# A change to a kernel

A Trainium2 kernel in Tile. Each change is traced through the code before it is run; then its result is given, and at the end why.

## The inputs

From the reference program:

~~~python
D_MODEL = 1024
BATCH = 1
SEQ = 1024
DEPTH = 2
HEAD_DIM = 64
A_WIDTH = D_MODEL // 2
A_HEADS = A_WIDTH // HEAD_DIM
CHUNK = 128
B_WIDTH = D_MODEL // 2
CONV_WIDTH = 31
IN_WIDTH = 2 * A_WIDTH + 2 * B_WIDTH
ATTN_HEADS = D_MODEL // HEAD_DIM
DILATED_PATTERNS = ((128, 1), (512, 4), (2048, 16))
BLOCK = 128
ROPE_THETA = 10000.0
D_FF = 2816
FFN_CONV_WIDTH = 3
EPS = 1e-6
NEG = -1e30
kernel_name = 'hybrid_gmlp_conformer_dilated_attn_block'
_drawn_inputs = setup_inputs
def setup_inputs(seed: int = 0) -> dict:
    key = jax.random.key(seed)
    keys = iter(jax.random.split(key, 32))
    n_even = (DEPTH + 1) // 2
    n_odd = DEPTH // 2
    f32 = jnp.float32
    def nrm(shape, scale):
        return jax.random.normal(next(keys), shape, f32) * scale
    def gain(shape):
        return 1.0 + nrm(shape, 0.02)
    return {
        'x': nrm((BATCH, SEQ, D_MODEL), 1.0),
        'even_norm_g': gain((n_even, D_MODEL)),
        'even_w_in': nrm((n_even, D_MODEL, IN_WIDTH), D_MODEL ** -0.5),
        'even_b_in': nrm((n_even, IN_WIDTH), 0.02),
        'even_v_ln_g': gain((n_even, A_WIDTH)),
        'even_v_ln_b': nrm((n_even, A_WIDTH), 0.02),
        'even_w_s': nrm((n_even, A_HEADS, CHUNK, CHUNK), CHUNK ** -0.5),
        'even_b_s': gain((n_even, A_HEADS, CHUNK)),
        'even_conv_w': nrm((n_even, CONV_WIDTH, B_WIDTH), CONV_WIDTH ** -0.5),
        'even_conv_b': nrm((n_even, B_WIDTH), 0.02),
        'even_conv_ln_g': gain((n_even, B_WIDTH)),
        'even_conv_ln_b': nrm((n_even, B_WIDTH), 0.02),
        'even_w_out': nrm((n_even, A_WIDTH + B_WIDTH, D_MODEL), (A_WIDTH + B_WIDTH) ** -0.5),
        'odd_norm_g': gain((n_odd, D_MODEL)),
        'odd_w_qkv': nrm((n_odd, D_MODEL, 3 * D_MODEL), D_MODEL ** -0.5),
        'odd_w_o': nrm((n_odd, D_MODEL, D_MODEL), D_MODEL ** -0.5),
        'ffn_norm_g': gain((DEPTH, D_MODEL)),
        'ffn_w_up': nrm((DEPTH, D_MODEL, 2 * D_FF), D_MODEL ** -0.5),
        'ffn_conv_w': nrm((DEPTH, FFN_CONV_WIDTH, 2 * D_FF), FFN_CONV_WIDTH ** -0.5),
        'ffn_conv_b': nrm((DEPTH, 2 * D_FF), 0.02),
        'ffn_w_down': nrm((DEPTH, D_FF, D_MODEL), D_FF ** -0.5),
        'final_norm_g': gain((D_MODEL,)),
    }
def setup_inputs(seed=0):
    import zlib
    import numpy as np
    out = dict(_drawn_inputs(seed))
    spreads = {}
    factors = {'even_norm_g': 3.247,
     'even_b_in': 3.333,
     'even_v_ln_g': 8.0,
     'even_v_ln_b': 8.0,
     'even_b_s': 6.438,
     'even_conv_b': 3.103,
     'even_conv_ln_g': 5.223,
     'even_conv_ln_b': 6.072,
     'odd_norm_g': 8.0,
     'ffn_norm_g': 3.229,
     'ffn_conv_b': 3.214,
     'final_norm_g': 2.74}
    for name, (base, spread) in spreads.items():
        noise = np.random.default_rng([zlib.crc32(name.encode()), seed]).standard_normal(out[name].shape)
        drawn = base * np.exp(spread * noise) if base else spread * noise
        out[name] = jnp.asarray(drawn.astype(out[name].dtype))
    for name, factor in factors.items():
        out[name] = (out[name] * factor).astype(out[name].dtype)
    return out
~~~

## The kernel

This version passes the check below. Parts that the changes do not touch are left out, as marked.

~~~python
from collections import deque
from contextlib import ExitStack
import numpy as np
import concourse.bass as bass
import concourse.tile as tile
from concourse import mybir
from concourse.masks import make_identity
from concourse._compat import with_exitstack
F32 = mybir.dt.float32
F32R = mybir.dt.float32r
AF = mybir.ActivationFunctionType
ALU = mybir.AluOpType
P = 128
D = 1024
S = 1024
NT = S // P
KT = D // P
HALF = 512
DEPTH = 2
AW = 512
NC4 = AW // P
A_HEADS = 8
CONV_W = 31
HD = 64
D_FF = 2816
NPAIR = D_FF // P
EPS = 1e-6
NEG = -1e30
O_GROUPS = ((0, 1), (2, 3, 4), (5, 6, 7))
DMA_TAPS = (6, 10, 9, 7)
PE_TAPS = 12
PE_TAPS_AT = 2
DIAG_AT = 12
DMA_PACE = 3
DMA_STEPS = 8
NORM_POOL = 6
N_EXTRA = 4
N_EXTRA2 = 2
V_LAG = 9
V_LOW = 2
MIX_LAG = 8
W_AT = 6
W_DELAY = 6
U_AHEAD = 16
U_NEXT = 2
V_SLACK = 2.5
QKV_ORDER = (("v", 0), ("v", 1), ("kq", 0), ("kq", 1), ("kq", 2), ("kq", 3),
             ("kq", 4), ("kq", 5), ("kq", 6), ("kq", 7), ("v", 2), ("v", 3))
# ... lines 49 to 54 stand in the diff
LATE_FIRST = 6
O_RATES = (0.25, 0.25, 0.3, 0.3, 0.3, 0.4, 0.4, 0.4)
H_TILES = 14
S_TILES = 23
NKP = NPAIR // 2
D_TAIL = 6
RAMP_AT = 56
W_SUMS_FROM = 4
W_SUMS_UP = 9
W_SUMS_AT = 20
START_AT = 8
N_PLAIN = 2
class Ticker:
    def __init__(self):
        self.t = 0
        self.due = {}
        self.hooks = []
    def after(self, n, fn, late=0):
        self.due.setdefault(self.t + n, []).append((late, len(self.due), fn))
    def tick(self, n=1):
        for _ in range(n):
            self.t += 1
            for _, _, fn in sorted(self.due.pop(self.t, []), key=lambda e: e[0]):
                fn()
            for h in self.hooks:
                h()
    def until(self, cond):
        guard = 0
        while not cond():
            self.tick()
            guard += 1
            assert guard < 10000
    def drain(self):
        while self.due:
            self.tick()
class Meter:
    def __init__(self, eng, fixed, per_elem):
        self.eng, self.fixed, self.per_elem = eng, fixed, per_elem
        self.backlog = 0.0
    def __getattr__(self, name):
        fn = getattr(self.eng, name)
        def call(*args, **kw):
            dst = kw["out"] if "out" in kw else args[name == "bn_stats"]
            n = 1
            for d in dst.shape[1:]:
                n *= d
            self.backlog += self.fixed + self.per_elem * n
            return fn(*args, **kw)
        return call
    def step(self, us):
        self.backlog = max(0.0, self.backlog - us)
@with_exitstack
def block_kernel(ctx, tc, io, out):
    nc = tc.nc
    ctx.enter_context(tc.manual_schedule())
    tk = Ticker()
    vec = Meter(nc.vector, 0.12, 1.06e-3)
    pool = Meter(nc.gpsimd, 0.12, 2.25e-3)
    tk.hooks.append(lambda: (vec.step(1.28), pool.step(1.3)))
    after, tick = tk.after, tk.tick
    cpool = ctx.enter_context(tc.tile_pool(name="cpool", bufs=1))
    smpool = ctx.enter_context(tc.tile_pool(name="smpool", bufs=6))
    hpool = ctx.enter_context(tc.tile_pool(name="hpool", bufs=H_TILES))
    spool = ctx.enter_context(tc.tile_pool(name="spool", bufs=S_TILES))
    pspool = ctx.enter_context(
        tc.tile_pool(name="pspool", bufs=8, space=bass.MemoryType.PSUM))
    dpool = ctx.enter_context(
        tc.tile_pool(name="dpool", bufs=1, space=bass.MemoryType.DRAM))
    uid = [0]
    def nm(base):
        uid[0] += 1
        return f"{base}_{uid[0]}"
    def stile(shape=(P, D), dt=F32, name="s"):
        return spool.tile(list(shape), dt, tag="s", name=nm(name))
    def bank(name="ps"):
        return pspool.tile([P, HALF], F32, tag="ps", name=nm(name))
    def htile(shape=(P, 2, D), dt=F32R, name="h"):
        return hpool.tile(list(shape), dt, tag="h", name=nm(name))
    def hpair(shape, name):
        t = htile([P, 2, int(np.prod(shape[1:]))], name=name)
# ... lines 135 to 150 left out
    def lo_of(lo, src, hi, eng=None):
        (eng or vec).tensor_tensor(lo, src, f32v(hi), op=ALU.subtract)
    def split(src, hi, lo, eng=None):
        hi_of(hi, src)
        lo_of(lo, src, hi, eng)
    class Weights:
        def __init__(self, groups):
            self.items = [s for g in groups for s in g]
            self.sizes = [len(g) for g in groups]
            self.gi = 0
# ... lines 161 to 165 left out
        def fetch(self):
            if self.nf < len(self.items):
                raw = stile(name="wr")
                nc.sync.dma_start(raw, self.items[self.nf])
                self.nf += 1
                self.raws.append(raw)
        def split_next(self, now=False):
            if not self.raws:
                self.fetch()
# ... lines 175 to 177 left out
            hi, lo = hpair([P, D], "w")
            hi_of(hi, raw)
            def low():
                lo_of(lo, raw, hi, self.lo_eng)
                self.fetch()
# ... lines 183 to 186 left out
            self.parts.append((hi, lo))
        def take(self, spread, delay=0):
            n = self.sizes[self.gi]
            self.gi += 1
# ... lines 191 to 193 left out
            if self.gi < len(self.sizes):
                left = self.sizes[self.gi] - len(self.parts)
# ... lines 196 to 224 left out
    class Normed:
# ... lines 226 to 234 left out
        def at(self, t):
            def pick(k, cs=slice(0, HALF)):
                hi, lo = self.block(t, k // 4)
                return hi[:, k % 4, cs], lo[:, k % 4, cs]
# ... lines 239 to 263 left out
    def norm_tile(i, x_t, gb, hT, on_pool, start=False, more=0):
# ... lines 265 to 271 left out
        def d():
            st["ps"] = []
            for b in range(2):
                ps = bank("psn")
                for k in range(4):
                    ks = slice((4 * b + k) * P, (4 * b + k + 1) * P)
                    nc.tensor.transpose(ps[:, k * P:(k + 1) * P], st["xn"][:, ks], ident)
                st["ps"].append(ps)
        def e():
            c0 = (i % 4) * P
            src = st["ps"]
            if hT.raw is not None:
                hT.raw[i] = r = stile([P, 2, HALF], name="xr")
                for b, ps in enumerate(src):
# ... lines 286 to 289 left out
            for b, ps in enumerate(src):
# ... lines 291 to 306 left out
    def first_half(hT, ws, outs):
        for q in range(2):
            x = hT.wait_tile(2 * q + 1)
            cs = slice(q * 256, q * 256 + 256)
            for n, (wh, wl) in enumerate(ws):
                whv = wh.rearrange("p (k c) -> p k c", k=KT)
                wlv = wl.rearrange("p (k c) -> p k c", k=KT)
                if q == 0:
                    outs[(n, 0)] = bank("psu")
                for k in range(KT):
                    mm3(outs[(n, 0)][:, cs], (whv[:, k, :], wlv[:, k, :]),
                        x(k, cs), k == 0, k == KT - 1)
                    if k % 4 == 3:
                        yield
    def up_units(hT, ws, outs, done=None, early=False, halves=(0, 1)):
# ... lines 322 to 325 left out
        for t in halves[1:] if early else halves:
            x = hT.wait(t)
            for n, (wh, wl) in enumerate(ws):
                whv = wh.rearrange("p (k c) -> p k c", k=KT)
                wlv = wl.rearrange("p (k c) -> p k c", k=KT)
                ps = bank("psu")
                outs[(n, t)] = ps
                for k in range(KT):
                    mm3(ps, (whv[:, k, :], wlv[:, k, :]), x(k), k == 0, k == KT - 1)
                    if k == KT - 1 and done is not None:
# ... lines 336 to 338 left out
    def drive(gen):
        for _ in gen:
            tick()
    def down_units(acts, ws, xs, then=None, to=None, tiles=range(NT)):
        to = to or xs
# ... lines 344 to 361 left out
    def tok_view(hi, lo):
        return (lambda i: hi[:, i * P:(i + 1) * P], lambda i: lo[:, i * P:(i + 1) * P])
    def mix(x_src, hT, then, late):
# ... lines 365 to 370 left out
        def diagonals():
            pe["d"] = []
            for m0 in range(0, PE_TAPS, KT):
                n = min(KT, PE_TAPS - m0)
# ... lines 375 to 382 left out
        def pe_taps():
            hh, hl = pe["h"]
            for t in range(2):
                ps = bank("psk")
                for m in range(PE_TAPS):
# ... lines 388 to 391 left out
                    for n, (d, h) in enumerate(((dh, hh), (dh, hl), (dl, hh))):
# ... lines 393 to 396 left out
                    if m % 2 == 1:
                        tick()
# ... lines 399 to 401 left out
        def queue_conv(c, h):
# ... lines 403 to 447 left out
            todo = [lambda j=j: dve_tap(j) for j in taps[n:]]
            if c < NC4 - 1:
                conv_todo.extend(todo)
            else:
                pe["taps"] = todo
# ... lines 453 to 531 left out
        for i in range(NT):
# ... lines 533 to 537 left out
            for k in range(KT):
                wh, wl = ws[k // 2]
                sl = slice((k % 2) * AW, (k % 2 + 1) * AW)
                mm3(ps, x(k, cs), (wh[:, sl], wl[:, sl]), k == 0, k == KT - 1)
                if k % 2 == 1:
                    if k == KT - 1:
                        v_chain(i, ps)
                    tick()
# ... lines 546 to 685 left out
        for ks in ((0, 1), (2, 3)):
            tk.until(lambda: all(k in yas for k in ks))
            down_group([yas[k] for k in ks], weights.take(4), xs)
# ... lines 689 to 750 left out
    def up_phase(n_pairs, src, consumer, each=lambda j: None):
        raws = {}
        first = [[] for _ in range(N_PLAIN)]
        def fetch(j):
            if j < n_pairs:
                raws[j] = (stile(name="wr"), stile(name="wr"))
                for n, w in enumerate(src(j)):
                    nc.sync.dma_start(raws[j][n], w)
        def view(part):
            return part.rearrange("p (k c) -> p k c", k=4)
        def first_part(j):
            hi, lo = stile(dt=F32R, name="wh"), stile(dt=F32R, name="wl")
            raw = raws[j][len(first[j])]
            hi_of(hi, raw)
            after(1, lambda: lo_of(lo, raw, hi))
            first[j].append((hi, lo))
        def start():
            fetch(0)
            after(START_AT, lambda: first_part(0))
            after(START_AT + 2, lambda: first_part(0))
            after(START_AT + 4, lambda: fetch(1))
# ... lines 772 to 776 left out
        def split_s(src, shape=(P, 2, HALF)):
            hi, lo = stile(shape, F32R, name="wh"), stile(shape, F32R, name="wl")
            hi_of(hi, src)
            after(1, lambda: lo_of(lo, src, hi))
            return hi, lo
# ... lines 782 to 812 left out
        def product(ps, a, b, first, last):
            (ah, al), (bh, bl) = a, b
            ah, al = view(ah), view(al)
            for k in range(4):
# ... lines 817 to 822 left out
                if k % 2 == 1:
                    tick()
# ... lines 825 to 833 left out
        def t_parts(i, m):
            if m not in T:
                T[m] = operand(f"t{m}")
            hi, lo = T[m]
            c = slice(i * P, (i + 1) * P)
            v = sums[i][m].rearrange("p (k t) -> p k t", k=4)
            split(v, hi[:, :, c], lo[:, :, c], pool if m == 4 else None)
# ... lines 841 to 883 left out
        def run(hT):
# ... lines 885 to 887 left out
            after(10, lambda: fetch(2))
# ... lines 889 to 894 left out
            for j in range(N_PLAIN):
                gens.append(plain(j, hT))
                for _ in range(8):
                    next(gens[j])
                    tick()
# ... lines 900 to 902 left out
            for n, m in enumerate((2, 1, 3, 4)):
# ... lines 904 to 906 left out
            after(12, lambda: fetch(3))
            for gen in gens:
                drive(gen)
            for j in range(N_PLAIN, n_pairs):
                plan(j + 1, 14)
                after(4, lambda j=j: fetch(j + 2))
# ... lines 913 to 968 left out
    def ffn_down(l, acts, x_src, tails, then, late):
# ... lines 970 to 976 left out
        steps = [(q, n) for q in range(7) for n in range(NKP)]
        todo_f, todo_p = deque(steps), deque(steps)
        def part(q, n):
            raw = raws.pop((q, n)).rearrange("p z c -> p (z c)")
            if (q, n) in steps[-2:]:
                hi, lo = stile(dt=F32R, name="abh"), stile(dt=F32R, name="abl")
            else:
                hi, lo = hpair([P, D], "ab")
            hi_of(hi, raw)
            after(1, lambda: lo_of(lo, raw, hi))
            ops[(q, n)] = (hi, lo)
        def ahead(n_f, n_p, done):
            while todo_f and len(steps) - len(todo_f) < done + n_f:
                q, n = todo_f.popleft()
                raws[(q, n)] = acts.load(*prods[q][:2], n)
            while todo_p and len(steps) - len(todo_p) < done + n_p:
# ... lines 993 to 1000 left out
        side.update({(1, 2 + 3 * i): (last_sums, W_SUMS_UP + i)
                     for i in range(NKP - W_SUMS_UP)})
        def one(q, n, i, ps, first, last):
            hi, lo = ops[(q, n)]
            c = slice(i * P, (i + 1) * P)
            for k, (a, b) in enumerate(((hi, hi), (hi, lo), (lo, hi))):
# ... lines 1007 to 1019 left out
        for q, (_, _, name, new, blocks) in enumerate(prods):
# ... lines 1021 to 1027 left out
            for m, (n, i) in enumerate(order):
# ... lines 1029 to 1042 left out
                if m % 2 == 1:
                    tick()
# ... lines 1045 to 1053 left out
    class Attention:
        def __init__(self):
            def dram(name, shape):
                return dpool.tile(list(shape), F32, tag=name, name=name)
            self.k, self.q, self.v = (dram(z + "_dram", [KT, 2, P, S]) for z in "kqv")
            self.l_dram = dram("l_dram", [KT, 16, P])
            self.o_dram = dram("o_dram", [KT, P, S])
            self.sets = {}
            self.late_ready = False
            def src(j):
                kind, n = QKV_ORDER[j]
                ms = (KT + n, n) if kind == "kq" else (2 * KT + 2 * n, 2 * KT + 2 * n + 1)
# ... lines 1066 to 1081 left out
        def late_weights(self):
            self.late_w = []
            def one(src):
                raw = stile(name="wr")
                nc.sync.dma_start(raw, src)
                def parts():
                    hi, lo = stile(dt=F32R, name="wh"), stile(dt=F32R, name="wl")
                    hi_of(hi, raw)
                    after(1, lambda: lo_of(lo, raw, hi))
                    self.late_w.append((hi, lo))
                after(4, parts)
            for n, w in enumerate(self.src(len(QKV_ORDER) - 1)):
                after(1 + 2 * n, lambda w=w: one(w))
        def late_block(self):
            raw = htile([P, 4, HALF], F32, "hr")
            nc.sync.dma_start(raw, self.hT.keep.rearrange("i p c -> p i c"))
            def parts():
                hi, lo = self.hT.blocks[(1, 0)] = operand("hT")
                v = raw.rearrange("p i (k t) -> p k i t", k=4)
                hv, lv = (z.rearrange("p k (i t) -> p k i t", i=4) for z in (hi, lo))
# ... lines 1102 to 1133 left out
        def rotate(self, raw, dst):
# ... lines 1135 to 1149 left out
            def lo():
# ... lines 1151 to 1160 left out
            after(9, lo)
# ... lines 1162 to 1183 left out
        def load_set(self, hp):
            if hp >= KT:
# ... lines 1186 to 1205 left out
        def run(self, x_dram, then, late):
# ... lines 1207 to 1242 left out
            JORDER = (3, 2, 0, 1)
            steps = [(hp, e, j, g) for hp in range(KT) for e in range(2) for j in JORDER
                     for g in range(j + 1)]
            s_at = {}
            for head in range(2 * KT):
# ... lines 1248 to 1262 left out
            diag = deque()
            def diag_tiles():
                for _ in range(VLAG):
                    tt = stile([P, 2, HALF], F32R, name="ttd")
                    pool.memset(f32v(tt[:, :, 0:P]), 0.0)
                    diag.append(tt)
            tts = {}
            pos = {}
            outs_o = {}
            def turn(hp, e, j, g):
                pa, pb = ptiles[(hp, e, j)]
                last = 2 * j + 1
                pt = bank("ppt")
                if g == j:
                    tt = diag[0]
                    diag.rotate(-1)
                else:
                    tt = stile([P, 2, HALF], F32R, name="tt")
                tts[(hp, e, j, g)] = tt
                c = 0
                for n, kb in enumerate(key_order(j, g)):
                    ks = slice(kb * P, (kb + 1) * P)
                    if kb == last:
                        c = P
                    else:
                        nc.tensor.transpose(pt[:, 256 * n:256 * n + P], pa[:, ks], ident)
                    nc.tensor.transpose(pt[:, 256 * n + P:256 * n + 256], pb[:, ks], ident)
                after(1, lambda: hi_of(tt[:, 0, c:], pt[:, c:]))
                after(3, lambda: lo_of(tt[:, 1, c:], pt[:, c:], tt[:, 0, c:]))
            def key_order(j, g):
                return (2 * g + 1, 2 * g) if g == j else (2 * g, 2 * g + 1)
            def value(hp, e, j, g):
                v2 = sets[hp][2][:, e]
                half = j // 2
                new = j in (3, 0) and g == 0
                if new:
                    pos[0] = bank("po")
                po = pos[0]
                c = slice((j % 2) * 256, (j % 2) * 256 + 256)
                tt = tts.pop((hp, e, j, g))
                last = 2 * j + 1
                for n, kb in enumerate(key_order(j, g)):
                    for z in range(2):
                        nc.tensor.matmul(po[:, c], v2[:, kb, :],
                                         tt[:, z, 256 * n:256 * n + 256],
                                         start=(g == 0 and n == 0 and z == 0),
                                         stop=(g == j and n == 1 and z == 1))
                if j in (2, 1) and g == j:
                    if hp not in outs_o:
                        outs_o[hp] = [stile(name="o") for _ in range(2)]
                    def ev():
                        for z in range(2):
                            o = outs_o[hp][z][e * HD:(e + 1) * HD,
                                              half * HALF:(half + 1) * HALF]
                            nc.scalar.copy(o, po[z * HD:(z + 1) * HD, :])
                        if e == 1 and j == 1:
                            finish_pair(hp)
                    after(1, ev)
            def finish_pair(hp):
                o, o2 = outs_o.pop(hp)
                eng = vec if hp == KT - 1 else pool
                ls = lsum[hp]
                st = {}
                def a():
                    vec.reciprocal(ls, ls)
                    eng.tensor_tensor(o, o, o2, op=ALU.add)
                def b():
                    st["ps"] = bank("psl")
                    nc.tensor.transpose(st["ps"][0:16, 0:P], ls, ident)
                def c():
                    st["row"] = smpool.tile([16, P], F32, tag="lrow", name=nm("lrow"), bufs=1)
                    nc.scalar.copy(st["row"], st["ps"][0:16, 0:P])
                    nc.sync.dma_start(l_dram[hp], st["row"])
                def d():
                    st["r"] = r = stile(name="r")
                    for e in range(2):
                        src = l_dram[hp, 8 * e:8 * e + 8, :].rearrange("a b -> (a b)")
                        nc.sync.dma_start(r[e * HD:(e + 1) * HD, :], src.partition_broadcast(HD))
                def f():
                    eng.tensor_tensor(o, o, st["r"], op=ALU.mult)
# ... lines 1343 to 1349 stand in the diff
                after(4, b)
                after(5, c)
                after(6, d)
                after(13, f)
            o_acts, w_o = {}, {}
            def o_split(hp, o):
                oh, ol = hpair([P, S], "o")
                split(o, oh, ol, pool if hp < KT - 1 else None)
                after(3 if hp < KT - 1 else 1,
                      lambda: o_acts.update({hp: tok_view(oh, ol)}))
            def fetch(hp, w):
                t = stile(name="wr" if w else "ot")
                nc.sync.dma_start(t, io["w_o"][hp * P:(hp + 1) * P, :] if w else o_dram[hp])
                def parts():
                    if not w:
                        o_split(hp, t)
                        return
# ... lines 1367 to 1379 stand in the diff
                xs[i] = stile(name="x")
                nc.sync.dma_start(xs[i], x_dram[i * P:(i + 1) * P, :])
            def units():
                yield from self.late_units()
                for n, ks in enumerate(O_GROUPS[:-1]):
                    while not ready(ks):
                        yield "wait"
                    xs = {}
                    for i in range(2):
                        x_load(xs, i)
                    def store(i, xs=xs):
                        nc.sync.dma_start(x_dram[i * P:(i + 1) * P, :], xs.pop(i))
                    for i in range(NT):
                        if i + 2 < NT:
# ... lines 1394 to 1400 stand in the diff
                state["want"] += n
                while state["done"] < state["want"] and not state["end"]:
                    got = next(fill, "end")
                    if got == "end":
                        state["end"] = True
                    elif got == "wait":
                        state["want"] = state["done"]
                        break
                    state["done"] += 1
            diag_tiles()
            while self.tails:
                self.tails.popleft()()
            self.late_block()
            for _ in range(LATE_FIRST):
                feed(1)
                tick()
            for gi in range(-LEAD, 0):
                for a in s_at.get(gi, ()):
                    do_scores(*a)
                feed(1)
# ... lines 1421 to 1426 stand in the diff
                    do_scores(*a)
                feed(O_RATES[hp] / 2)
                tick()
                turn(*step)
                feed(O_RATES[hp] / 2)
                if gi >= VLAG:
                    value(*steps[gi - VLAG])
                tick()
            for step in steps[-VLAG:]:
                feed(1)
                tick(2)
                value(*step)
            while not state["end"]:
                feed(1)
                tick()
            xn = {}
            for i in range(3):
                x_load(xn, i)
            ks = O_GROUPS[-1]
            n = len(ks) - 1
            tk.until(lambda: ready(ks[:n]))
            banks = [(i, t) for i in range(NT) for t in range(2)]
            ps = {}
            def part(b, js):
                i, t = b
                sl = slice(t * HALF, (t + 1) * HALF)
                if b not in ps:
                    ps[b] = bank("psd")
# ... lines 1455 to 1461 stand in the diff
            late()
            f = then(xn)
            for m, b in enumerate(banks):
                i, t = b
                if t == 0 and i + 3 < NT:
                    x_load(xn, i + 3)
                part(b, (n,) if m < O_OPEN else range(n + 1))
                def add(b=b):
                    x = xn[b[0]][:, b[1] * HALF:(b[1] + 1) * HALF]
# ... lines 1471 to 1477 stand in the diff
    def mix_groups():
        w_in = [io["w_in"][m].rearrange("p k c -> p (k c)") for m in range(16)]
        g = [[w_in[8 + c], w_in[12 + c]] for c in range(NC4)]
        g += [[io["w_v"][k] for k in range(4)]]
        g += [[w_in[c]] for c in range(NC4)]
        return g + [rows(io["w_out"], ks) for ks in ((0, 1), (2, 3), (4, 5, 6, 7))]
    gain_row = {"mix": 0, "attn": 1, "ffn0": 2, "ffn1": 3}
    x_drams = {ph: dpool.tile([S, D], F32, tag=f"x_{ph}", name=f"x_{ph}")
               for ph in ("ffn0", "attn", "ffn1")}
    def norm_into(ph):
        gb = load_gain(gain_row[ph])
        hT = Normed(True, dpool.tile([4, P, HALF], F32, tag="keep", name="keep")
                    if ph == "attn" else None)
        def then(xs):
            def f(i):
                norm_tile(i, xs[i], gb, hT, i < NORM_POOL, more=2 * (ph == "ffn1"))
                nc.sync.dma_start(x_drams[ph][i * P:(i + 1) * P, :], xs[i])
            return f
        return hT, then
    def final(xs):
        gb = load_gain(4)
        st = {}
        def square(i, h):
            if i not in st:
                st[i] = stile(name="xn"), smpool.tile([P, 8], F32, tag="smf",
                                                      name=nm("smf"), bufs=8)
            xn, sm = st[i]
            sl = slice(h * HALF, (h + 1) * HALF)
            nc.scalar.activation(xn[:, sl], xs[i][:, sl], AF.Square,
                                 accum_out=sm[:, 5 * h:5 * h + 1])
            if h:
                vec.tensor_scalar(sm[:, 6:7], sm[:, 5:6], 1.0 / D, EPS,
                                  op0=ALU.mult, op1=ALU.add)
        def f(i):
            xn, sm = st[i]
            x_t = xs[i]
            def mean():
                vec.scalar_tensor_tensor(sm[:, 1:2], sm[:, 0:1], 1.0 / D, sm[:, 6:7],
                                         op0=ALU.mult, op1=ALU.add)
                inv_sqrt_seed(sm, col(1), col(2))
            def fin():
                inv_sqrt_newton(sm, col(1), col(2), col(3), col(4))
                for t in range(2):
                    sl = slice(t * HALF, (t + 1) * HALF)
                    vec.scalar_tensor_tensor(xn[:, sl], x_t[:, sl], sm[:, 4:5], gb[:, sl],
                                             op0=ALU.mult, op1=ALU.mult)
                    nc.sync.dma_start(out[i * P:(i + 1) * P, sl], xn[:, sl])
            square(i, 0)
            after(1, mean, 1)
            after(2, fin, 1)
        f.early = square
        return f
    weights = Weights(mix_groups())
    hT = Normed()
    xs = []
    for i in range(NT):
        xt = stile(name="x0")
        nc.sync.dma_start(xt, io["x"][i * P:(i + 1) * P, :])
        xs.append(xt)
        if i == 0:
            gb = load_gain(gain_row["mix"])
        if i == 3:
            weights.fetch()
            weights.fetch()
    b_in = param("b_in", [P, 16])
    cw = param("cw", [P, NC4, CONV_W])
    cb = param("cb", [P, NC4])
    clng = param("clng", [P, NC4])
    clnb = param("clnb", [P, NC4])
    bs = param("bs", [P, A_HEADS])
    for i in range(NT):
        after(i + 1 + (i >= 4), lambda i=i: norm_tile(i, xs[i], gb, hT, False, True))
    weights.lo_eng = pool
    for n in range(2):
        after(W_AT + n, lambda: weights.split_next(True), n)
    tk.until(lambda: hT.done[0] >= 2 and len(weights.parts) == 2)
    weights.lo_eng = None
    class Next:
        def __init__(self, ph):
            self.ph = ph
# ... lines 1558 to 1594 left out
def layout(i):
# ... lines 1596 to 1604 left out
    a = {
# ... lines 1606 to 1621 left out
        "w_o": i["odd_w_o"][0],
# ... lines 1623 to 1628 left out
def kernel(**inputs):
# ... lines 1630 to 1632 left out
    named.update(shape_constants())
# ... lines 1634 to 1645 left out
~~~

## The check

Each version is built for the chip and then run in the instruction-level simulator with its race detector on. The run must end, and the outputs must be finite and agree with the reference within bounds. A version can fail by a data race, a semaphore race, a deadlock, NaN or inf, wrong values, a read of memory that it has not written, or a refusal by the build. The simulator fills memory that was never written with NaN and refuses most reads of bytes that still belong to an earlier tile. Tile gives a tile its slot at its first write; tiles of one tag take their slots in the order in which the code first writes them, while other ready work may be reordered; a deadlock over slots is found when the kernel is built. The race detector takes semaphore waits and drains, with what follows from them, as order. Queue order serves between TensorE's matmuls and transposes, except in the row-tile case below; on another engine it does not order a compute instruction's write after an earlier compute instruction's read, whatever the distance. It also counts as data races, when nothing orders them, two engines on one PSUM bank and 32-partition quadrant, reads included; two matmuls from different row tiles of one tiling mode into one bank and quadrant; and two Pool instructions in which different Q7 cores both read or both write the same 16 partitions, the cores being counted from each operand's start partition. A wait on an engine's compute instruction covers its earlier compute instructions. Most reads of SBUF or PSUM bytes last written under another tensor's name are refused, padding included.

## Change 1, to the kernel above

~~~diff
--- before.py
+++ after.py
@@ -49,6 +49,8 @@
 LEAD = 7
 VLAG = 4
 SET_AT = 11
+O_PACE = 4
+O_LAST_AT = 12
 O_OPEN = 6
 S_STEPS = ((3, 0, 0), (3, 1, 1), (2, 0, 4), (2, 1, 5), (0, 0, 7), (0, 1, 8), (1, 0, 8), (1, 1, 9))
 LATE_SPLIT = 6
@@ -1343,7 +1345,7 @@
                     if hp < KT - 1:
                         nc.sync.dma_start(o_dram[hp], o)
                         if hp == O_GROUPS[0][-1]:
-                            after(4, lambda: group(0))
+                            after(4, lambda: group(O_GROUPS[0]))
                     else:
                         o_split(hp, o)
                 after(1, a)
@@ -1367,13 +1369,11 @@
                     hi, lo = hpair([P, D], "w")
                     hi_of(hi, t)
                     after(1, lambda: lo_of(lo, t, hi))
-                    w_o[hp] = (hi, lo)
+                    after(2, lambda: w_o.update({hp: (hi, lo)}))
                 after(6, parts)
-            def group(n, pace=3):
-                todo = [(k, w) for k in O_GROUPS[n] for w in (True, False)
-                        if w or k < KT - 1]
-                for m, (k, w) in enumerate(todo):
-                    after(1 + pace * m, lambda k=k, w=w: fetch(k, w))
+            def group(ks):
+                for m, (k, w) in enumerate((k, w) for k in ks for w in (True, False)):
+                    after(1 + O_PACE * m, lambda k=k, w=w: fetch(k, w))
             def ready(ks):
                 return all(k in o_acts and k in w_o for k in ks)
             def x_load(xs, i):
@@ -1394,7 +1394,10 @@
                             x_load(xs, i + 2)
                         yield from down_units([o_acts[k] for k in ks], [w_o[k] for k in ks],
                                               xs, store, tiles=[i])
-                    after(1, lambda n=n: group(n + 1, 3 if n else 2))
+                    if n < len(O_GROUPS) - 2:
+                        after(1, lambda n=n: group(O_GROUPS[n + 1]))
+                    else:
+                        after(1, lambda: fetch(KT - 1, True))
             fill = units()
             state = {"done": 0, "want": 0.0, "end": False}
             def feed(n):
@@ -1421,6 +1424,8 @@
                 tick(2)
             for gi, step in enumerate(steps):
                 hp = step[0]
+                if gi == len(steps) - O_LAST_AT:
+                    group(O_GROUPS[-1][:-1])
                 if gi % 20 == 0:
                     after(2 * VLAG + 2, lambda hp=hp: self.load_set(hp + 1))
                 for a in s_at.get(gi, ()):
@@ -1455,7 +1460,8 @@
                 for j in js:
                     (ah, al), w = o_acts[ks[j]], w_o[ks[j]]
                     mm3(ps[b], (ah(i), al(i)), [z[:, sl] for z in w], j == 0, j == n)
-                    tick()
+                    if j % 2 == 1 or j == n:
+                        tick()
             for b in banks[:O_OPEN]:
                 part(b, range(n))
             tk.until(lambda: ready(ks))
@@ -1471,7 +1477,7 @@
                     vec.tensor_tensor(x, ps[b], x, op=ALU.add)
                 after(1, add)
                 if t:
-                    after(2, lambda i=i: f(i))
+                    after(1, lambda i=i: f(i))
             return xn
     def rows(w, ks):
         return [w[k * P:(k + 1) * P, :] for k in ks]
~~~

### Trace

1. Hunks in order.
   - Constants: `O_PACE = 4` and `O_LAST_AT = 12` are added.
   - `finish_pair`: `group(0)` becomes `group(O_GROUPS[0])`.
   - `parts`: `w_o[hp]` is now filled two ticks later.
   - `group`: takes heads instead of an index, with pace 4, and loses the `k < KT - 1` filter. It touches tag "s" (raws) and tag "h" (pairs).
   - `units`: after O group 0 it queues group 1; after group 1 it queues only `fetch(KT - 1, True)`.
   - Main loop: at step `len(steps) - 12` it queues heads 5 and 6.
   - `part`: ticks less often ("ps" banks, pacing only).
   - Closing loop: `f(i)` moves from two ticks to one after the add.

2. Names and indices. `O_GROUPS = ((0, 1), (2, 3, 4), (5, 6, 7))`. The first call gets (0, 1). In `units`, n runs over 0 and 1: n=0 satisfies `n < len(O_GROUPS) - 2` (0 < 1) and queues (2, 3, 4); n=1 queues the weight of head 7. The main loop passes `O_GROUPS[-1][:-1]` = (5, 6). Could the removed filter let `fetch(7, False)` read `o_dram[7]`, which is never written? No call of `group` contains 7, so that read does not arise. Head 7's activation still comes from `o_split(hp, o)` in `f` of `finish_pair`. Every head from 0 to 7 gets one weight and one activation.

3. Is `o_dram[6]` written before the moved read? Each hp has 2·(4+3+1+2) = 20 steps, 160 in all. The last step of hp 6 is gi 139, and its `value` comes at gi 143. Two ticks per step, counting step 0's start as tick 0: gi 143 starts at 286, `value` is after one tick (287), `ev` at 288 calls `finish_pair(6)`, and `after(13, f)` gives 301, where `nc.sync.dma_start(o_dram[hp], o)` is issued. The group call is at gi 148, tick 296. Its fetches are m=0 (w5) at 297, m=1 (o5) at 301, m=2 (w6) at 305, m=3 (o6) at 309. Tick 309 follows 301, so the store precedes the load in the code and the DRAM tile's dependency makes the load wait. `o_dram[5]` was stored 20 steps earlier. The margin for head 6 is 8 ticks, and nothing between those points ticks differently: each main loop turn has exactly two `tick()` calls.

4. Group 1 and `o_dram[4]`. Group 0 starts four ticks after head 1's store, and group 1 follows the completion of all of group 0's `down_units`. Its last entry, o4, moves from 1+2·5 = 11 to 1+4·5 = 21 ticks after the call. That is later than before, so the read only moves away from the store of head 4.

5. `w_o` delay. `parts` at +0 writes hi; +1 writes lo; +2 publishes the pair. Before, publication preceded the emission of lo. `ready` now turns true only when both halves have been emitted, so matmuls cannot read lo before its writer. For o, `split` emits both before publishing.

6. Do waits on `ready` end? `tk.until(lambda: ready(ks[:n]))` with n=2 needs 5 and 6. Both are queued at step 148 unconditionally and complete by about tick 309+6+3 = 318; the loop alone ends at 320. Then `ready(ks)` needs w7: the generator queues it with `after(1, ...)` before it is exhausted, and `while not state["end"]` runs it to exhaustion. The 6+2 ticks after the fetch run inside `until`. o7 comes from `finish_pair(7)`, driven by the same ticks.

7. "h" slots, 14. Is there room when heads 5 and 6 load while group 1 is unfinished? Each head takes one weight pair and one activation pair, each `htile([P, 2, D])`. Group 1 holds 6 and heads 5, 6 hold 4. `load_set(8)` returns at `if hp >= KT`, and set 6's last `value` was at gi 143, so only set 7 remains. `sets[hp][2][:, e]` indexes three parts; the allocation of a set stands in lines left out. At three tiles the sum is 13 of 14. If group 0 is still running at 148, it holds 4, with 4 new and 3, making 11; group 1 is queued only after group 0 finishes, giving 13 again. w7 follows the end of group 1's matmuls, and by then six slots are being released by work already emitted ahead of it.

8. "s" slots, 23. Around gi 152 the printed lines suggest 4 diagonal tiles, up to 4 other `tt` tiles, up to four score pairs (8), 2 `o` tiles, up to 3 x tiles and 2 raws at pace 4 (a weight raw lives 7 ticks). That is 23, though the score tiles' allocation is left out. An excess would make the first write of the next "s" tile hold until an earlier tile's readers finish. A cycle needs a release emitted behind the held write that depends on it; none was found in the printed lines.

9. `part` and PSUM. For `range(2)`: j=1 ticks. For `(2,)`: j == n ticks. For `range(3)`: ticks at j=1 and j=2. Every call ticks at least once, so the add of bank m is emitted during bank m+1's call. At m=6, adds 0 to 4 are out and only bank 5 is pending when the new bank is written: 1+1 of 8, plus two `psn` banks per tile in the norm. The earlier opened banks are unchanged at six, leaving two, enough for `psl`. The accumulation flags `j == 0, j == n` are untouched, one group per bank.

10. `f` at +1. For t=1, `after(1, add)` then `after(1, ...f(i))` enter the same due list with late 0; `sorted(..., key=lambda e: e[0])` is stable, so add comes before f. The add for (i, 0) was emitted in an earlier tick. `f` reads `xs[i]` and stores it, after both writes in code order, hence with a tracked dependency. Faster tiles put more norm chains in flight; the chain's stages are partly left out, but tile 0 and 1 are spaced by at least two ticks and later ones by four, against six `sm` slots.

11. Engines: new emissions are the same copies and subtractions as before, `o_split` on pool between SBUF tiles, no GpSimd operand in PSUM.

12. Weighing. The riskiest new access is the early load of `o_dram[6]`, closed by `after(1 + O_PACE * m, ...)`, which places it 8 ticks after the store. The remaining risk is slot pressure in "h" and "s" at steps 148 to 160, where the totals fit but partly rest on lines left out. No fault was found; the forecast is a pass.

Verdict before the run: it passes the check (chance of passing: 82 in 100).

### Result

The version passed the check.

## Why change 1 passed

A near version read memory that it had not written, or went out of bounds:

~~~text
RuntimeError: Attempt to read data for sbuf tensor w_2245_13482 (id: 1496) accessed memory that's potentially conflicting with
  - q_2056_12557 (line 134, id: 1404)
~~~

From that version to this one:

~~~diff
--- before.py
+++ after.py
@@ -1370,5 +1370,5 @@
                     hi_of(hi, t)
                     after(1, lambda: lo_of(lo, t, hi))
-                    w_o[hp] = (hi, lo)
+                    after(2, lambda: w_o.update({hp: (hi, lo)}))
                 after(6, parts)
             def group(ks):
~~~

The weakest place is head 7's weight. It is now fetched alone, by `after(1, lambda: fetch(KT - 1, True))`, and hi and lo are halves of one `htile([P, 2, ...])`, so writing hi takes the slot while the lo half still holds the earlier tile's bytes.

Let the generator end at tick T. The fetch runs at T+1 and `parts` at T+7, which writes hi; lo follows at T+8. The six opening `part(b, range(n))` calls now tick once each, at `j == 1`, so they also end at T+7. In the near version `w_o[hp] = (hi, lo)` makes `ready(ks)` true there, provided `o_acts[7]` is already out (15 ticks after the last `value`), `until` returns without a tick, and `part(b, (n,))` emits matmuls on lo before `lo_of`. That fits a read of `w_2245_13482` over bytes of `q_2056_12557`. Head 7 is likely; the message names no head. `after(2, ...)` publishes at T+9, after lo.

The rule, from the message and the check: most reads of bytes still belonging to an earlier tile are refused, a matmul's operand among them.

In the kernel before the change, w7 was the last entry of `group(2, 3)`, with `parts` at offset 19, the tick at which head 6's `o_acts` made `ready(ks[:n])` true. Twelve opening ticks then let lo out. In the other groups an activation comes last.

On a chip. No chip run of this version is shown, and a pass in the simulator leaves that open.

The trace in hindsight. Step 5 decided it: `ready` "turns true only when both halves have been emitted". It did not show that the old publication would now fail.

Step 6 is false: "The 6+2 ticks after the fetch run inside `until`". The fetch is at T+1 and the six opening calls reach T+7, so at most two of the eight run there.

Step 1 is false in "from two ticks to one after the add": both offsets count from the end of the `part` call, so `f(i)` moves from one tick after the add to the add's own tick, as step 10 has it.

Step 10 is false in "later ones by four": banks 4 and 5 tick once each, so `f(2)` follows `f(1)` by two ticks; four begins with `f(3)`.

Step 7's three tiles per set, step 8's score tiles and step 10's norm chain rest on left-out lines. The pass settles the slot doubts for this build only.

To carry over. When a prefetch is reordered or ticks are thinned, recount for each flag that publishes a two-part tile whether its last part is emitted before the first poll that can see the flag, especially for an item now fetched alone and last.
